# A change to a kernel

A Trainium2 kernel in raw Bass. Each change is traced through the code before it is run; then its result is given, and at the end why.

## The inputs

From the reference program:

~~~python
D_MODEL = 1024
BATCH = 1
SEQ = 512
DEPTH = 1
DEC_BATCH = 8
DEC_SEQ = 8
PAST_LEN = 4096
PAGE_SIZE = 128
N_META = 16
D_LRU = 1024
LRU_BLOCKS = 16
LRU_BW = D_LRU // LRU_BLOCKS
LRU_CONV = 4
LRU_C = 8.0
ML_HEADS = 4
D_ML = 1024
ML_DH = D_ML // ML_HEADS
MLSTM_CHUNK = 64
D_FF = 2816
FFN_CONV = 3
N_IN = D_LRU + 4 * D_ML + 2 * ML_HEADS + 2 * D_MODEL
EPS = 1e-6
kernel_name = "hawk_mlstm_parallel_gated_convffn_step"
~~~

The reference program's inputs, by name, type and shape:

~~~text
x_prompt: float32 [1, 512, 1024]
x_sample: float32 [8, 8, 1024]
state_lru_conv: float32 [1, 8, 3, 1024]
state_lru_h: float32 [1, 8, 1024]
state_mlstm_C: float32 [1, 8, 4, 256, 256]
state_mlstm_n: float32 [1, 8, 4, 256]
state_mlstm_m: float32 [1, 8, 4]
state_ffn_conv: float32 [1, 8, 2, 5632]
meta_tokens: float32 [16, 1024]
norm1_g: float32 [1, 1024]
w_in: float32 [1, 1024, 7176]
b_in: float32 [1, 7176]
lru_conv_w: float32 [1, 4, 1024]
lru_conv_b: float32 [1, 1024]
lru_w_r: float32 [1, 16, 64, 64]
lru_b_r: float32 [1, 1024]
lru_w_i: float32 [1, 16, 64, 64]
lru_b_i: float32 [1, 1024]
lru_lambda: float32 [1, 1024]
mlstm_head_g: float32 [1, 1024]
w_branch_a: float32 [1, 1024, 1024]
w_branch_b: float32 [1, 1024, 1024]
w_out: float32 [1, 1024, 1024]
norm2_g: float32 [1, 1024]
w_up: float32 [1, 1024, 5632]
ffn_conv_w: float32 [1, 3, 5632]
ffn_conv_b: float32 [1, 5632]
w_down: float32 [1, 2816, 1024]
final_g: float32 [1024]
~~~

## The kernel

This version passes the check below. Parts that the changes do not touch are left out, as marked.

~~~python
import numpy as np
import concourse.bass as bass
from concourse import mybir
from contextlib import ExitStack
F32 = mybir.dt.float32
F32R = mybir.dt.float32r
ALU = mybir.AluOpType
ACT = mybir.ActivationFunctionType
AX = mybir.AxisListType
ds = bass.ds
D = 1024
P = 128
KT = D // P
SEQ, META = 512, 16
TP = SEQ + META
NB, LS = 8, 8
T = TP + NB * LS
# ... lines 18 to 21 left out
TT = -(-T // P)
LAST = T - (TT - 1) * P
# ... lines 24 to 27 left out
FF = 2816
UPT = 2 * FF // P
HK = FF // P // 2
# ... lines 31 to 35 left out
D_MAX = 1.0e22
COL_I = D + 4 * D
COL_F = COL_I + HEADS
COL_GA = COL_F + HEADS
# ... lines 40 to 52 stand in the diff
B_WB = B_GB + 8
B_OUT = B_WB + 8
B_FFN = B_OUT + 8
B_HALF = 2 * HK + 8
B_END = B_FFN + 2 * B_HALF
# ... lines 58 to 97 left out
TW = TT * P
# ... lines 99 to 103 left out
def z_of_keys(kappa):
    h, j = divmod(kappa, NKW)
    return NZ * h + (j + 1 if j < TT else TT + 4 * (j - TT + 1))
T_WB = T_NEXT
# ... lines 108 to 114 stand in the diff
US0 = UP0 + SEQ
UG = FW - 1 + LS
UW_F = US0 + UG * NS
CV_N = SEQ + UG * NB
FFN_SLOTS = 4
def ffn_tile(h, idx):
    return T_FFN + B_HALF * h + idx
def ffn_bank(n):
    h, idx = divmod(n, B_HALF)
# ... lines 124 to 132 left out
class Chain:
    def __init__(self, eng, sem):
        self.eng, self.sem, self.base, self.n = eng, sem, 0, 0
# ... lines 136 to 139 left out
    def wait(self):
        self.eng.wait_ge(self.sem, self.base + self.n)
    def link(self, ins):
        self(ins)
        self.wait()
# ... lines 145 to 159 left out
def flat(ap):
    return ap.rearrange("p o t -> p (o t)")
def hybrid_layer(nc, a, o):
    w_in, b_in = a["w_in"][0], a["b_in"][0]
    ctx = ExitStack()
    with ctx:
        base = 16512
        def sb(name, shape, off, dt=F32):
            return nc.alloc_sbuf_tensor_at(name, shape, dt, offset=base + off)
        def sem(name):
            return ctx.enter_context(nc.semaphore(name))
        o_a = 6 * SLOT
        o_c = o_a + 16 * TB
        o_b = o_c + 8 * TB
        o_h = o_b + 8 * TB
        o_p = o_h + 85568
# ... lines 176 to 186 left out
        resid = sb("resid", [P, 8, T], o_b)
# ... lines 188 to 230 left out
        end = [SLOT * n + 4 * D for n in range(6)]
# ... lines 232 to 236 left out
        mask = sb("mask", [P, 2, P], end[5])
        gbs = sb("sig_gb", [P, 8, T], o_h)
        mh = sb("mh", [P, 8, T], o_h + SB, F32R)
        ml = sb("ml", [P, 8, T], o_h + SB + 8 * TB, F32R)
# ... lines 241 to 247 stand in the diff
        up = sb("up", [P, 2, UW_F], r)
# ... lines 249 to 259 stand in the diff
            if i % 3 == 0:
                return whi3[:, :], wlo3[:, :]
# ... lines 262 to 268 stand in the diff
        ones = sb("ones", [P, P], r + 512)
        wt = [sb("w_t0", [P, TW], r + 1024), wt1]
        gq = sb("gate_rows", [P, TW], r + 1024 + 4 * TW)
        r += 1024 + 8 * TW
        nst = sb("n_state", [P, NS, 8], r)
        misc = sb("misc", [P, 256], r + 288)
        cp = [cp0, sb("c_prompt1", [P, 2, VW], r + 1312)]
# ... lines 276 to 282 stand in the diff
        gT = misc[:, 208:208 + 4 * TT]
        guard = misc[:, 228:228 + 4 * TT]
        nss, ng, rtok = misc[:, 144:149], misc[:, 152:157], misc[:, 160:165]
        wsum = misc[:, 168:170]
        ntmp = misc[:, 172:172 + 2 * NB].rearrange("p (b i) -> p b i", i=2)
        adram = nc.dram_tensor("decay_rows", [HEADS, TW], F32, kind="Internal").ap()
        edram = nc.dram_tensor("inter_rows", [HEADS, T], F32, kind="Internal").ap()
        ring = ctx.enter_context(nc.psum_tensor("ring", [P, 2, 2, 512], F32))
        bank = ctx.enter_context(nc.psum_tensor("bank", [P, 4, 512], F32))
        wide = [ring[:, s].rearrange("p h t -> p (h t)") for s in range(2)]
# ... lines 293 to 300 left out
        def bank2(s):
            return bank[:, 2 * s:2 * s + 2].rearrange("p h t -> p (h t)")
        def of(z, t0=0, t1=T):
            return z[:, BEGIN + t0:BEGIN + t1]
        def halves(m0):
            return (m0, HALF), (HALF, T)
        def turned(name, h):
            if h:
                return wide[TILES[name, h] % 2]
            return bank2(1 if name == "ltok" else 0)
# ... lines 311 to 317 stand in the diff
        x_in = [sem(f"x_in{i}") for i in range(TT)]
        rows_in = [sem("rows_in0"), sem("rows_in1")]
        gate_rows_in, x2_in = sem("gate_in"), sem("x2_in")
        const_done, gate_zero, x_scaled, xn_hi = (
# ... lines 322 to 333 left out
        cp_out = sem("cp_out")
# ... lines 335 to 347 left out
        res_done, res_evicted, fc_done, fc_evicted = (
            sem("res_done"), sem("res_evicted"), sem("fc_done"), sem("fc_evicted"))
        hb_hi, hb_lo, m_done, m_hi, m_lo = (
            sem("hb_hi"), sem("hb_lo"), sem("m_done"), sem("m_hi"), sem("m_lo"))
        sq_sum = sem("sq_sum")
        xsq_done, ssum_done, x2_hi, x2_lo, frms, rbc_done = (
            sem("xsq_done"), sem("ssum_done"), sem("x2_hi"), sem("x2_lo"),
# ... lines 355 to 364 stand in the diff
        block = ctx.enter_context(nc.Block())
        @block.sync
        def _(sp):
            def kview(w, kt_):
                return w.rearrange("(k p) m -> p k m", p=P)
            def load(b, slot, src, c0, k0=0, kn=KT):
# ... lines 371 to 382 left out
            def load_x(dst, sems):
                sp.dma_start(dst[0:META, 0], meta).then_inc(sems[0], 16)
                sp.dma_start(dst[META:P, 0], xp[0:P - META]).then_inc(sems[0], 16)
                for i in range(1, TT - 1):
                    sp.dma_start(dst[:, i], xp[P * i - META:P * i - META + P]).then_inc(sems[i], 16)
                sp.dma_start(dst[0:TAIL, TT - 1], xp[SEQ - TAIL:SEQ]).then_inc(sems[TT - 1], 16)
                sp.dma_start(dst[TAIL:LAST, TT - 1], xs).then_inc(sems[TT - 1], 16)
            load_x(x_tok, x_in)
            def params(arrived, group):
                for rtile, r0, src in group:
                    sp.dma_start(rows[r0:r0 + src.shape[0], rtile], src).then_inc(arrived, 16)
            sp.wait_ge(gate_zero, 1)
            g0 = stage[:, 0, 0:D].rearrange("p (k m) -> p k m", m=P)
            for c0, at in ((COL_I, 0), (COL_F, 32)):
                sp.dma_start(g0[:, :, at:at + HEADS],
                             w_in.rearrange("(k p) m -> p k m", p=P)[:, :, c0:c0 + HEADS]
# ... lines 399 to 405 stand in the diff
                    (6, 0, a["state_lru_conv"][0, 4:8].rearrange("b j (f c) -> (b j f) c", c=P))))
            sp.dma_start(rows[0:2 * UPT, 7:7 + NB],
                         a["state_ffn_conv"][0].rearrange("b j (f c) -> (j f) b c", c=P)).then_inc(rows_in[1], 16)
# ... lines 409 to 446 left out
            sp.dma_start(o["p_lru_conv"][0, 0], conv_out[0:3, :]).then_inc(lru_out, 16)
            sp.dma_start(o["s_lru_conv"][0].rearrange("b j c -> (b j) c"), conv_out[3:27, :]).then_inc(lru_out, 16)
            sp.dma_start(o["p_lru_h"].rearrange("l b (f c) -> (l b f) c", c=P), h_out[0:8, :]).then_inc(lru_out, 16)
            sp.dma_start(o["s_lru_h"].rearrange("l b (f c) -> (l b f) c", c=P), h_out[8:72, :]).then_inc(lru_out, 16)
# ... lines 451 to 460 left out
            def c_load(h, idx):
# ... lines 462 to 465 left out
                if h + 1 < HEADS and idx >= 6:
                    sp.wait_ge(tile_done, TILES["ltok", h + 1] + 1)
# ... lines 468 to 473 left out
            def spread_load(h):
# ... lines 475 to 477 left out
                sp.dma_start(wt[s][:, :], adram[h:h + 1, :].to_broadcast([P, TW])).then_inc(a_in[s], 16)
                sp.dma_start(ebcs[s][:, :], edram[h:h + 1, :].to_broadcast([P, T])).then_inc(eg_in[s], 16)
# ... lines 480 to 487 left out
            sp.wait_ge(lru_out, 64)
            sp.wait_ge(tile_done, T_WA + 8)
            spread_load(1)
            sp.dma_start(o["p_mlstm_m"][0].rearrange("b h -> h b"), mout[:, 0:1]).then_inc(m_out, 16)
            with nc.allow_non_contiguous_dma(reason="32 single values"):
                sp.dma_start(o["s_mlstm_m"][0].rearrange("b h -> h b"), mout[:, 1:NS]).then_inc(m_out, 16)
# ... lines 494 to 502 left out
            for h in range(HEADS):
# ... lines 504 to 511 left out
                sp.dma_start(o["p_mlstm_C"][0, 0, h].rearrange("(i p) v -> p i v", p=P), cp[h % 2][:, :, 0:DH]
                             ).then_inc(cp_out, 16)
# ... lines 514 to 529 left out
            sp.wait_ge(cp_out, 16 * HEADS)
# ... lines 531 to 539 left out
            sp.dma_start(o["p_mlstm_n"].rearrange("l b h (i p) -> (l b h i) p", p=P), n_rows[0:8, :]).then_inc(n_out, 16)
            sp.dma_start(o["s_mlstm_n"].rearrange("l b h (i p) -> (l b h i) p", p=P), n_rows[8:72, :]).then_inc(n_out, 16)
            stream(B_OUT, a["w_out"][0], 0)
            for h in range(2):
                b0 = B_FFN + B_HALF * h
                with sp.Fori(0, HK) as i:
                    for j in range(2):
                        b = b0 + 2 * i + j
# ... lines 548 to 569 stand in the diff
                            down(i, j)
# ... lines 571 to 581 stand in the diff
                    sp.dma_start(yp[P * i - META:P * i - META + P], y[:, i]).then_inc(y_out, 16)
# ... lines 583 to 589 stand in the diff
        def _(pool):
            st = Chain(pool, pool_step)
            pool.memset(stage[:, 0, 0:D], 0.0).then_inc(gate_zero, 1)
            st.link(pool.memset(ident[:, :], 0.0))
            st.link(pool.memset(mask[:, :, :], 0.0))
            st.link(pool.memset(misc[:, :], 1.0))
            st.wait()
            st.link(pool.memset(eps, EPS))
            pool.memset(ones[:, :], 1.0).then_inc(const_done, 1)
            pool.wait_ge(const_done, 1)
            st.link(pool.affine_select(out=ident[:, :], in_=ident[:, :], compare_op=ALU.not_equal, fill=1.0, base=0,
# ... lines 601 to 603 left out
            st.wait()
# ... lines 605 to 611 left out
            st.wait()
            for j in range(1, 4):
                st(pool.memset(mask[2 * PAIR * j:2 * PAIR * j + PAIR, 1, :], NEG))
            st.wait()
# ... lines 616 to 618 left out
            st.wait()
            pool.memset(misc[:, 200:201], 0.0).then_inc(const_done, 1)
# ... lines 621 to 628 left out
            w_, l_ = gate_weight()
            pool.wait_ge(w_hi, 1)
            pool.tensor_tensor(l_[:, 0:D], stage[:, 0, 0:D], w_[:, 0:D].bitcast(F32), ALU.subtract).then_inc(w_lo, 1)
# ... lines 632 to 637 left out
            st.wait()
# ... lines 639 to 643 left out
            for i in range(2 * B_HALF):
                b, n = B_FFN + i, D if i % B_HALF < 2 * HK else HK * P
                w_, l_ = ffn_weight(i)
# ... lines 647 to 650 left out
        def _(act):
            st = Chain(act, act_step)
            def hi(b, slot, n, t, loaded):
                act.wait_ge(w_loaded[slot], loaded)
                if t is not None:
                    act.wait_ge(tile_done, t)
                act.activation(whi[:, slot, 0:n], stage[:, slot, 0:n], ACT.Copy).then_inc(w_hi, 1)
# ... lines 658 to 661 left out
            def evict(t, out, in_, func, **kw_):
                act.wait_ge(tile_evicted, t)
                act.wait_ge(tile_done, t + 1)
# ... lines 665 to 677 left out
            for i in range(TT):
# ... lines 679 to 687 left out
                act.activation(rms[0:n, i:i + 1], ss[0:n, i:i + 1], ACT.Sqrt, scale=1.0 / D,
                               bias=eps[0:n]).then_inc(rms_done, 1)
# ... lines 690 to 766 left out
            def evict_u(g):
                t = T_U + g
                z = bank2(1) if g == 0 else wide[t % 2]
                bias = cols[:, C_BIN + g:C_BIN + g + 1]
# ... lines 771 to 782 left out
            def project(n):
# ... lines 784 to 793 left out
                bias = cols[:, C_BIN + 8 * (part + 1) + 2 * h + j:][:, 0:1]
# ... lines 795 to 885 left out
            act.wait_ge(tile_done, T_WB)
# ... lines 887 to 890 left out
            def wb_pair(i, residual):
                for j in range(2):
# ... lines 893 to 897 left out
                    act.activation(flat(mh[:, ds(f, 1), M0:]), flat(merged[:, ds(f, 1), M0:]), ACT.Copy).then_inc(m_hi, 1)
# ... lines 899 to 906 left out
            act.activation(n_rows[:, :], by[0:72, 0:P], ACT.Copy).then_inc(n_ready, 1)
# ... lines 908 to 911 left out
            def ffn_hi(i):
                b, n = B_FFN + i, D if i % B_HALF < 2 * HK else HK * P
                act.wait_ge(w_loaded[b % 2], loads_of(b))
                if i:
                    act.wait_ge(tile_done, T_FFN + i - 2)
                act.activation(ffn_weight(i)[0][:, 0:n], stage[:, b % 2, 0:n], ACT.Copy).then_inc(w_hi, 1)
            def out_pair(i, final=False):
                for j in range(2):
# ... lines 920 to 927 left out
                    act.activation(flat(xh[:, ds(f, 1), M0:]), flat(resid[:, ds(f, 1), M0:]), ACT.Copy,
                                   scale=cols[:, ds(f + C_N2, 1)]).then_inc(x2_hi, 1)
                    act.activation(xsq[:, j, M0:], flat(resid[:, ds(f, 1), M0:]), ACT.Square).then_inc(xsq_done, 1)
# ... lines 931 to 933 left out
            def rms_root():
                act.wait_ge(ssum_done, 1)
                act.activation(rbc[:, M0:], of(bank2(0), M0), ACT.Sqrt, scale=1.0 / D, bias=eps).then_inc(frms, 1)
            rms_root()
            ffn_hi(2)
            for h in range(2):
                i0 = B_HALF * h
# ... lines 941 to 943 left out
                def product_hi(k_):
                    act.wait_ge(prod_done, HK * h + k_ + 1)
                    act.activation(gh[:, k_], pr[:, :], ACT.Copy).then_inc(g_hi, 1)
                for k_ in range(HK):
                    if h or k_:
                        ffn_hi(i0 + 2 * k_ + 2)
                    if k_:
                        gelu(k_ - 1)
                    ffn_hi(i0 + 2 * k_ + 3)
# ... lines 953 to 955 left out
                ffn_hi(i0 + 2 * HK + 2)
                product_hi(HK - 1)
                if h == 0:
# ... lines 959 to 985 stand in the diff
            stt, ts, tt, cpy = dve.scalar_tensor_tensor, dve.tensor_scalar, dve.tensor_tensor, dve.tensor_copy
            def mul_add(out, in0, scalar, in1, op0=ALU.mult, op1=ALU.add):
                return stt(out=out, in0=in0, scalar=scalar, in1=in1, op0=op0, op1=op1)
            for i in (1, 3):
# ... lines 990 to 993 left out
                stt(out=sq_tok[1][:, :], in0=x_tok[:, i], scalar=1.0, in1=x_tok[:, i], op0=ALU.mult, op1=ALU.mult,
                    accum_out=ss[:, i:i + 1]).then_inc(x_sq, 1)
                for i_ in (i - 1, i) if i == 1 else (2, 3, 4):
                    n = P if i_ < TT - 1 else LAST
                    dve.wait_ge(rms_done, i_ + 1)
                    st.link(dve.reciprocal(rms[0:n, i_:i_ + 1], rms[0:n, i_:i_ + 1]))
                    ts(x_tok[0:n, i_], x_tok[0:n, i_], rms[0:n, i_:i_ + 1], None, ALU.mult).then_inc(x_scaled, 1)
# ... lines 1001 to 1024 left out
            def lru_rates():
                L_ = cols[:, C_LAM:C_LAM + 8]
                mul_add(lam[0], L_, -1.0, L_, ALU.mult, ALU.max).then_inc(lam_abs, 1)
# ... lines 1028 to 1032 left out
                ts(negc, lam[4], -LRU_C, None, ALU.mult).then_inc(negc_ready, 1)
                st(cpy(nst[:, 1:NS, :], cols[:, C_NS:C_NS + 64].rearrange("p (b n) -> p b n", n=8)))
            def conv(f):
                dve.wait_ge(tile_evicted, T_U + 1 + f)
                if f == 0:
                    st.wait()
# ... lines 1039 to 1044 left out
                mul_add(uc[:, f], u[:, f, LW - 1:UW], w[LW - 1], uc[:, f]).then_inc(conv_done, 1)
            sam = slice(TP, T)
            def first(ap):
# ... lines 1048 to 1050 left out
            def lru_square(p):
# ... lines 1052 to 1057 left out
                st.wait()
                mul_add(t_[:, :], rg[:, :], 1.0, t_[:, :], ALU.add, ALU.mult).then_inc(lru_q, 1)
# ... lines 1060 to 1070 left out
            def lru_lo(p):
                dve.wait_ge(lru_hi, p + 1)
                st.wait()
                x, rest = uc[:, p], cols[:, C_LC[0]:C_LC[0] + NB * LS]
# ... lines 1075 to 1191 left out
            for h in range(HEADS):
# ... lines 1193 to 1217 left out
                for c in range(TT):
# ... lines 1219 to 1268 left out
                    st.wait()
# ... lines 1270 to 1277 left out
                    mul_add(rtok, nss, 1.0 / DH, ng, ALU.mult, ALU.add).then_inc(var_done, 1)
# ... lines 1279 to 1282 left out
                    for i in range(TT):
                        ts(nt[:, i, 0:DH], nt[:, i, 0:DH], rtok[:, i:i + 1], None, ALU.mult).then_inc(nt_scaled, 1)
# ... lines 1285 to 1289 left out
                    for j in range(2):
# ... lines 1291 to 1296 left out
                        st.wait()
# ... lines 1298 to 1304 left out
            tt(wlo[:, b % 2, 0:D], stage[:, b % 2, 0:D], whi[:, b % 2, 0:D].bitcast(F32), ALU.subtract).then_inc(w_lo, 1)
            def wb_pair(i):
                for j in range(2):
                    f, t = 2 * i + j, T_WB + 2 * i + j
                    g_, m_ = gbs[:, ds(f, 1), M0:], merged[:, ds(f, 1), M0:]
                    dve.wait_ge(tile_done, t + 1)
                    dve.wait_ge(tile_evicted, t)
                    tt(flat(g_), of(wide[(T_WB + j) % 2], M0), flat(g_), ALU.mult).then_inc(tile_evicted, 1)
                    dve.wait_ge(tile_evicted, t + 1)
                    tt(flat(m_), flat(m_), flat(g_), ALU.add).then_inc(m_done, 1)
# ... lines 1315 to 1319 left out
            dve.wait_ge(cp_out, 16 * HEADS)
            with dve.Fori(0, 4) as i:
                wb_pair(i)
            dve.wait_ge(tile_evicted, T_OUT)
            dve.wait_ge(res_evicted, 8)
            def out_pair(i):
                for j in range(2):
                    f, t = 2 * i + j, T_OUT + 2 * i + j
                    r_ = resid[:, ds(f, 1), M0:]
                    dve.wait_ge(tile_done, t + 1)
                    tt(flat(r_), of(wide[(T_OUT + j) % 2], M0), flat(r_), ALU.add).then_inc(tile_evicted, 1)
                    dve.wait_ge(x2_hi, f + 1)
                    mul_add(flat(xl[:, ds(f, 1), M0:]), flat(r_), cols[:, ds(f + C_N2, 1)],
                            flat(xh[:, ds(f, 1), M0:]).bitcast(F32), ALU.mult, ALU.subtract).then_inc(x2_lo, 1)
                    dve.wait_ge(xsq_done, f + 1)
                    st.wait()
                    st(tt(rbc[:, M0:], rbc[:, M0:], xsq[:, j, M0:], ALU.add))
            st(dve.memset(rbc[:, :], 0.0))
            st.loop(0, 4, 2, out_pair)
            st.wait()
            dve.memset(misc[:, 204:205], 0.0).then_inc(sq_sum, 1)
# ... lines 1341 to 1346 stand in the diff
                    idx = 2 * k_ + j
                    t, ft = ffn_tile(h, idx), k_ + HK * h + UPT // 2 * j
                    z, U = ffn_out(B_HALF * h + idx), up[:, j]
                    dve.wait_ge(tile_done, t + 1)
                    st(tt(grouped(U[:, US0:UW_F - UG], UG)[:, :, FW - 1:], grouped(of(z, TP), LS),
                          grouped(rbc[:, TP:T], LS), ALU.mult))
                    tt(U[:, 0:US0], of(z, M0, TP), rbc[:, M0:TP], ALU.mult).then_inc(tile_evicted, 1)
                    st(cpy(grouped(U[:, US0:UW_F - UG], UG)[:, :, 0:FW - 1], hist[:, :, ft:ft + UPT + 1:UPT]))
                    dve.wait_ge(tile_evicted, t + 1)
                    st(cpy(flast[:, ft].rearrange("p (b l) -> p b l", l=2),
                           grouped(U[:, US0 - 2:UW_F - 2], UG)[:, :, 0:2]))
                    st.wait()
                def conv(k_, j):
                    ft = k_ + HK * h + UPT // 2 * j
                    U, c_ = up[:, j], cv[:, j, 0:CV_N]
                    w = [cols[:, C_FCW[m] + ft:C_FCW[m] + ft + 1] for m in range(FW)]
                    bias = cols[:, C_FCB + ft:C_FCB + ft + 1]
# ... lines 1364 to 1370 left out
                def product(k_):
# ... lines 1372 to 1374 left out
                    st.wait()
                    st(tt(grouped(pr[:, SEQ:TD], LS), grouped(cv[:, 0, US0:US0 + UG * NB], UG)[:, :, 0:LS],
                          grouped(cv[:, 1, US0:US0 + UG * NB], UG)[:, :, 0:LS], ALU.mult))
                    tt(pr[:, 0:SEQ], cv[:, 0, 0:SEQ], cv[:, 1, 0:SEQ], ALU.mult).then_inc(prod_done, 1)
                def product_lo(k_):
                    dve.wait_ge(g_hi, HK * h + k_ + 1)
                    tt(gl[:, k_], pr[:, :], gh[:, k_].bitcast(F32), ALU.subtract).then_inc(g_lo, 1)
                if h:
                    dve.wait_ge(tile_done, T_FFN + B_HALF)
                for k_ in range(HK):
                    evict_up(k_, 0)
                    if k_:
                        product(k_ - 1)
                        st.wait()
                        dve.wait_ge(prod_done, HK * h + k_)
                    conv(k_, 0)
                    if k_:
                        product_lo(k_ - 1)
                    evict_up(k_, 1)
                    conv(k_, 1)
# ... lines 1395 to 1410 stand in the diff
                if not isinstance(t, int) or t >= 2:
                    pe.wait_ge(tile_evicted, t - 1)
            def split_product(z, slot, kn, xh_, xl_, wait_k=None, ks=None, weight=None, m0=0):
                wh, wl = weight or (whi[:, slot], wlo[:, slot])
                for kk in ks or range(kn):
                    if wait_k:
                        wait_k(kk)
                    for m, (w, x) in enumerate(((wh, xh_), (wh, xl_), (wl, xh_))):
                        for t0, t1 in halves(m0):
                            last = pe.matmul(of(z, t0, t1), w[:, kk * P:kk * P + P], x[:, kk, t0:t1],
                                             start=kk == 0 and m == 0, stop=kk == kn - 1 and m == 2)
                return last
            def gemm(b, t, bslot, tslot, kn, xh_, xl_, wait_k=None, m0=M0):
                pe.wait_ge(w_lo, b + 1)
                begin(t)
                split_product(wide[tslot], bslot, kn, xh_, xl_, wait_k, m0=m0).then_inc(tile_done, 1)
            pe.wait_ge(const_done, 2)
            def row_transposes(t, m0, m1):
# ... lines 1429 to 1432 left out
                last.then_inc(tile_done, 1)
            pe.wait_ge(rows_in[0], 16 * 11)
            row_transposes(T_COLS, *COL_GROUPS[0])
            pe.wait_ge(x_scaled, TT)
            def token_transposes(dst, f, src):
                for i in range(TT):
                    n = P if i < TT - 1 else LAST
                    last = pe.transpose(dst[:, P * i:P * i + n], src[0:n, i, P * f:P * f + P], ident[0:n, 0:n])
                return last
            def gate_step(kk):
                pe.wait_ge(w_lo, 1)
                pe.wait_ge(tile_evicted, T_XN + kk + 1)
                return split_product(bank2(0), 0, KT, xh, xl, ks=[kk], weight=gate_weight())
            def first_step(kk):
                pe.wait_ge(w_lo, 2)
                return split_product(bank2(1), 1, KT, xh, xl, ks=[kk])
            for f in range(8):
                begin(T_XN + f)
                token_transposes(wide[(T_XN + f) % 2], f, x_tok).then_inc(tile_done, 1)
                if f >= 3:
# ... lines 1453 to 1459 stand in the diff
            row_transposes(T_COLS2 + 1, *COL_GROUPS[2])
            gate_step(6)
            gate_step(7).then_inc(tile_done, 1)
            for kk in (5, 6):
                first_step(kk)
            first_step(7).then_inc(tile_done, 1)
            def lru_gates(p):
# ... lines 1467 to 1481 left out
                for hf in range(2):
                    c_ = slice(UH * hf, UH * hf + UH)
                    for g, k_, m_ in ((0, A, A), (0, B, B), (1, A, B), (1, B, A)):
                        x_ = us[p % 2][k_, c_] if g else uc[k_, p, c_]
# ... lines 1486 to 1492 left out
            def fill(h, n, ks=range(KT)):
# ... lines 1494 to 1502 left out
                if ks[-1] == KT - 1:
                    last.then_inc(tile_done, 1)
# ... lines 1505 to 1513 left out
            def k_tokens(h):
# ... lines 1515 to 1519 left out
                tokens(turned("ktok", h), k[h % 2], range(4)).then_inc(tile_done, 1)
            def v_tokens(h):
                if h:
                    begin(TILES["vtok", h])
                    tokens(turned("vtok", h), vf, range(4)).then_inc(tile_done, 1)
# ... lines 1525 to 1530 left out
                tokens(turned("ltok", h), vf, [4], DH).then_inc(tile_done, 1)
# ... lines 1532 to 1558 left out
            for h in range(HEADS):
# ... lines 1560 to 1564 left out
                def score(c):
# ... lines 1566 to 1570 left out
                    for jj in range(2):
                        last = pe.matmul(X(n), chunk(k[s], jj, c), q[s][:, jj, P * c:P * c + P] if c < 4 else windows(q[s][:, jj, P * c:T]), start=jj == 0, stop=jj == 1,
                                         skip_group_check=True)
                    last.then_inc(scores, 1)
                def values(c):
# ... lines 1576 to 1613 left out
                    for ii in range(2):
                        pe.matmul(Y(n)[:, DH:VW], qn[:, ii, :], ones[:, 0:1], start=False, stop=False,
                                  skip_group_check=True)
# ... lines 1617 to 1625 left out
                    def outers(g):
                        kappa = NKW * h + TT + g
                        pe.wait_ge(kw_done, kappa + 1)
                        for ii in range(2):
                            for j in range(4):
                                rows_ = slice(32 * j, 32 * j + 32)
                                lz = pe.matmul(bank[:, j, DH * ii:DH * ii + DH], kw[kappa % 3][rows_, P * ii:P * ii + P],
                                               vt[s][rows_, c, 0:DH], start=True, stop=True, tile_position=(32 * j, 0),
                                               skip_group_check=True)
# ... lines 1635 to 1674 left out
            pe.transpose(by[0:72, 0:P], nst[:, :, :].rearrange("p b n -> p (b n)"), ident[:, :]).then_inc(n_turned, 1)
            for f in range(2, 8):
# ... lines 1677 to 1682 left out
                for e in range(2 if f >= 4 else 0):
# ... lines 1684 to 1686 left out
                    token_transposes(bank2(e), n, x_tok2).then_inc(res_done, 1)
# ... lines 1688 to 1699 left out
            def ffn_begin(n):
# ... lines 1701 to 1704 left out
                elif ffn_bank(n) < 2:
                    pe.wait_ge(tile_evicted, T_FFN + n - 1)
# ... lines 1707 to 1718 left out
            for h in range(2):
                n0 = B_HALF * h
                for idx in range(2 * HK):
                    ffn_begin(n0 + idx)
                    ffn_steps(n0 + idx, KT, xh, xl, range(KT), x2_arrived if n0 + idx == 0 else None
                              ).then_inc(tile_done, 1)
                d0 = n0 + 2 * HK
                def arrived(kk):
                    pe.wait_ge(g_lo, HK * h + kk + 1)
                def down_steps(m, ks, wait_k=None):
                    return ffn_steps(d0 + m, HK, gh, gl, ks, wait_k, META, META)
                for m in range(2):
                    ffn_begin(d0 + m)
                    down_steps(m, range(HK - 1), None if m else arrived)
                for m in range(2):
                    down_steps(m, [HK - 1], None if m else arrived).then_inc(tile_done, 1)
# ... lines 1735 to 1760 stand in the diff
        "w_out", "norm2_g", "w_up", "ffn_conv_w", "ffn_conv_b", "w_down", "final_g"]
_OUTS = [("y_prompt", (1, SEQ, D)), ("y_sample", (NB, LS, D)),
         ("p_lru_conv", (1, 1, 3, D)), ("p_lru_h", (1, 1, D)), ("p_mlstm_C", (1, 1, HEADS, DH, DH)),
         ("p_mlstm_n", (1, 1, HEADS, DH)), ("p_mlstm_m", (1, 1, HEADS)), ("p_ffn_conv", (1, 1, 2, 2 * FF)),
         ("s_lru_conv", (1, NB, 3, D)), ("s_lru_h", (1, NB, D)), ("s_mlstm_C", (1, NB, HEADS, DH, DH)),
         ("s_mlstm_n", (1, NB, HEADS, DH)), ("s_mlstm_m", (1, NB, HEADS)), ("s_ffn_conv", (1, NB, 2, 2 * FF))]
# ... lines 1767 to 1780 left out
~~~

## The check

Each version is built for the chip and then run in the instruction-level simulator with its race detector on. The run must end, and the outputs must be finite and agree with the reference within bounds. A version can fail by a data race, a semaphore race, a deadlock, NaN or inf, wrong values, a read of memory that it has not written, or a refusal by the build. The simulator fills memory that was never written with NaN and refuses most reads of bytes that still belong to an earlier tile. The race detector takes semaphore waits and drains, with what follows from them, as order. Queue order serves between TensorE's matmuls and transposes, except in the row-tile case below; on another engine it does not order a compute instruction's write after an earlier compute instruction's read, whatever the distance. It also counts as data races, when nothing orders them, two engines on one PSUM bank and 32-partition quadrant, reads included; two matmuls from different row tiles of one tiling mode into one bank and quadrant; and two Pool instructions in which different Q7 cores both read or both write the same 16 partitions, the cores being counted from each operand's start partition. A wait on an engine's compute instruction covers its earlier compute instructions. Most reads of SBUF or PSUM bytes last written under another tensor's name are refused, padding included.

## Change 1, to the kernel above

~~~diff
--- before.py
+++ after.py
@@ -40,13 +40,13 @@
 COL_GB = COL_GA + D
 C_N1, C_N2, C_BIN, C_BGA, C_BGB, C_CW, C_CB, C_BR, C_BI = 0, 8, 16, 56, 64, 72, 104, 112, 120
 C_LAM, C_HG, C_H0 = 128, 136, 144
-C_NS, C_FCB = 256, 320
+C_NS, C_FCB, C_FG = 256, 320, 364
 C_FCW = (384, 384 + UPT, 512)
 C_LC = (640, 768)
 C_FC = 896
 NROW = 15
 COL_GROUPS = ((0, 2), (2, 9), (9, NROW))
-ROWS = [128, 80, 108, 88, 44, 96, 96] + [88] * 8
+ROWS = [128, 80, 116, 88, 44, 96, 96] + [88] * 8
 B_GATE, B_U, B_GA, B_HEAD0, B_WA = 0, 1, 9, 17, 25
 B_HEAD = B_WA
 B_GB = B_HEAD + 8 * HEADS
@@ -108,7 +108,8 @@
 T_OUT = T_WB + 8
 T_FFN = T_OUT + 8
 T_FIN = T_FFN + 2 * B_HALF
-FC = -(-UPT // KT)
+FC_SET = P // 18
+FC = -(-UPT // FC_SET)
 TB = 4 * T
 SLOT = 4 * HK * P
 UP0 = FW - 1
@@ -241,7 +242,7 @@
         x_tok2 = sb("x_tok2", [P, TT, D], o_h + SB + 16 * TB)
         xsq = sb("x_sq", [P, 2, T], o_c)
         rbc = sb("rstd", [P, T], o_c + 2 * TB)
-        fout = sb("f_out", [18, 2, D], o_c + 3 * TB)
+        fout = sb("f_out", [18 * FC_SET, FC, P], o_c + 3 * TB)
         gh = sb("gh", [P, HK, TD], o_h, F32R)
         gl = sb("gl", [P, HK, TD], o_h + HK * TB, F32R)
         r = o_h + 2 * HK * TB
@@ -249,11 +250,10 @@
         cv = sb("conv", [P, 2, CV_N + 4], r + 8 * UW_F)
         r += 8 * UW_F + 8 * (CV_N + 4)
         flast = sb("f_last", [P, UPT, 18], r)
-        fgb = sb("final_g_b", [P, D], r + 72 * UPT)
         pr = sb("product", [P, TD], o_c + 3 * TB + 8 * D)
         whi3 = sb("whi_third", [P, HK * P], o_p - 2 * SLOT, F32R)
         wlo3 = sb("wlo_third", [P, HK * P], o_p - SLOT, F32R)
-        assert r + 72 * UPT + 4 * D <= o_p - 2 * SLOT
+        assert r + 72 * UPT <= o_p - 2 * SLOT
         def gate_weight():
             return whi3[:, :], wlo3[:, :]
         def ffn_weight(i):
@@ -262,7 +262,8 @@
             s = (B_FFN + i % 3 - 1) % 2
             return whi[:, s], wlo[:, s]
         y = sb("y", [P, TT, D], o_h)
-        fsq = sb("fin_sq", [P, D], o_h + 4 * TT * D)
+        fsq = [sb("fin_sum", [P, TW], o_a), sb("fin_sq0", [P, TW], o_a + 4 * TW), sb("fin_sq1", [P, TW], o_a + 8 * TW)]
+        facc, f7 = fsq[0], sb("fin_last", [P, TW], o_a + 12 * TW)
         cols = sb("cols", [P, NROW * P], o_p)
         r = o_p + 512 * NROW
         ident = sb("ident", [P, P], r)
@@ -276,7 +277,7 @@
         ss, rms, eps, one = misc[:, 0:5], misc[:, 8:13], misc[:, 16:17], misc[:, 17:18]
         qb, negc = misc[:, 24:32], misc[:, 32:40]
         lam = [misc[:, 40 + 8 * n:48 + 8 * n] for n in range(6)]
-        ssf, rmsf = misc[:, 96:101], misc[:, 104:109]
+        rmsf = misc[:, 104:109]
         gbias = misc[0:HEADS, 112:114]
         mst = misc[0:HEADS, 120:128]
         mout = misc[0:HEADS, 128:137]
@@ -311,7 +312,10 @@
         def ffn_out(n):
             s = ffn_bank(n)
             return wide[(T_FFN + s) % 2] if s < 2 else bank2(s - 2)
-        final = [*wide, bank2(0), bank2(1)]
+        late_ring = [wide[(T_FFN + m) % 2] for m in range(2)]
+        final = [bank2(0), bank2(1), late_ring[1], late_ring[0], bank2(0)]
+        fsum = late_ring[0][:, 0:2], late_ring[0][:, 512:512 + TT - 2]
+        CUT = 2 * P
         w_loaded = [sem("w_loaded0"), sem("w_loaded1")]
         w_hi, w_lo = sem("w_hi"), sem("w_lo")
         tile_done, tile_evicted = sem("tile_done"), sem("tile_evicted")
@@ -355,10 +359,12 @@
             sem("frms"), sem("rbc_done"))
         gate_conv, gelu_done, prod_done, g_hi, g_lo = (
             sem("gate_conv"), sem("gelu_done"), sem("prod_done"), sem("g_hi"), sem("g_lo"))
-        fin_rms = sem("fin_rms")
-        fg_in = sem("fg_in")
+        fin_sq, fin_acc, fin_gain, fin_first, fin_last, fin_sum, fin_root, fin_rms, fin_turned = (
+            sem("fin_sq"), sem("fin_acc"), sem("fin_gain"), sem("fin_first"), sem("fin_last"), sem("fin_sum"),
+            sem("fin_root"), sem("fin_rms"), sem("fin_turned"))
+        y_act, y_dve = sem("y_act"), sem("y_dve")
         y_out = sem("y_out")
-        lru_out, n_out, m_out, f_out = sem("lru_out"), sem("n_out"), sem("m_out"), [sem("f_out0"), sem("f_out1")]
+        lru_out, n_out, m_out, f_out = sem("lru_out"), sem("n_out"), sem("m_out"), sem("f_out")
         act_step, dve_step, pool_step = sem("act_step"), sem("dve_step"), sem("pool_step")
         def aview(ap):
             return ap.rearrange("(r c) -> r c", c=P)
@@ -399,7 +405,7 @@
                              ).then_inc(w_loaded[0], 16)
             load(1, 1, w_in, slice(0, P))
             params(rows_in[1], ((2, 0, a["state_mlstm_n"][0].rearrange("b h (i c) -> (b h i) c", c=P)),
-                    (2, 64, aview(a["ffn_conv_b"][0])),
+                    (2, 64, aview(a["ffn_conv_b"][0])), (2, 108, aview(a["final_g"])),
                     (3, 0, a["ffn_conv_w"][0, 0:2].rearrange("j (f c) -> (j f) c", c=P)),
                     (4, 0, aview(a["ffn_conv_w"][0, 2])),
                     (5, 0, a["state_lru_conv"][0, 0:4].rearrange("b j (f c) -> (b j f) c", c=P)),
@@ -548,22 +554,20 @@
                         sp.wait_ge(w_lo, b - 1)
                         load(b, (b0 + j) % 2, a["w_up"][0], ds(FF * j + P * (HK * h) + P * i, P))
                 if h == 0:
-                    sp.wait_ge(tile_evicted, T_OUT + 8)
-                    sp.dma_start(fgb[:, :], a["final_g"].rearrange("(o d) -> o d", o=1).to_broadcast([P, D])
-                                 ).then_inc(fg_in, 16)
                     sp.wait_ge(n_out, 32)
                 b1 = b0 + 2 * HK
                 def down(i, j):
                     b = b1 + 2 * i + j
                     sp.wait_ge(w_lo, b - 1)
                     load(b, (b1 + j) % 2, a["w_down"][0], ds(256 * i + 128 * j, P), HK * h, HK)
-                def fc_store(n):
-                    sp.wait_ge(fc_evicted, n + 1)
-                    w_ = min(D, 2 * FF - D * n)
-                    sp.dma_start(o["p_ffn_conv"][0, 0, :, D * n:D * n + w_], fout[0:2, n % 2, 0:w_]
-                                 ).then_inc(f_out[n % 2], 16)
-                    sp.dma_start(o["s_ffn_conv"][0].rearrange("b j c -> (b j) c")[:, D * n:D * n + w_],
-                                 fout[2:18, n % 2, 0:w_]).then_inc(f_out[n % 2], 16)
+                def fc_store(j):
+                    def blocks(rows_):
+                        c = rows_.rearrange("r (ft c) -> r ft c", c=P)
+                        return c[:, j:UPT:FC_SET]
+                    n, r0 = len(range(j, UPT, FC_SET)), 18 * j
+                    sp.dma_start(blocks(o["p_ffn_conv"][0, 0]), fout[r0:r0 + 2, 0:n]).then_inc(f_out, 16)
+                    sp.dma_start(blocks(o["s_ffn_conv"][0].rearrange("b j c -> (b j) c")), fout[r0 + 2:r0 + 18, 0:n]
+                                 ).then_inc(f_out, 16)
                 if h == 0:
                     with sp.Fori(0, 4) as i:
                         for j in range(2):
@@ -571,11 +575,13 @@
                 else:
                     for m in range(8):
                         down(m // 2, m % 2)
-                    for n in range(FC):
-                        fc_store(n)
+                    sp.wait_ge(fc_evicted, 1)
+                    for j in range(FC_SET):
+                        fc_store(j)
             yp, ys = o["y_prompt"][0], o["y_sample"].rearrange("b l d -> (b l) d")
             for i in range(TT):
-                sp.wait_ge(tile_evicted, T_FIN + i + 1)
+                sp.wait_ge(y_act, i + 1)
+                sp.wait_ge(y_dve, i + 1)
                 if i == 0:
                     sp.dma_start(yp[0:P - META], y[META:P, 0]).then_inc(y_out, 16)
                 elif i < TT - 1:
@@ -583,7 +589,7 @@
                 else:
                     sp.dma_start(yp[SEQ - TAIL:SEQ], y[0:TAIL, i]).then_inc(y_out, 16)
                     sp.dma_start(ys, y[TAIL:LAST, i]).then_inc(y_out, 16)
-            for s, n in ((lru_out, 4), (m_out, 2), (cp_out, 4), (n_out, 2), (f_out[0], 6), (f_out[1], 6),
+            for s, n in ((lru_out, 4), (m_out, 2), (cp_out, 4), (n_out, 2), (f_out, 2 * FC_SET),
                          (y_out, 6)):
                 sp.wait_ge(s, 16 * n)
         @block.gpsimd
@@ -959,27 +965,51 @@
                     for i in range(2 * HK + 3, B_HALF + 2):
                         ffn_hi(i)
                 else:
+                    def square(m):
+                        act.wait_ge(tile_evicted, ffn_tile(1, 2 * HK + m) + 1)
+                        if m >= 3:
+                            act.wait_ge(fin_acc, m - 2)
+                        act.activation((facc if m == 0 else fsq[1 + m % 2])[:, META:T], resid[:, m, META:], ACT.Square
+                                       ).then_inc(fin_sq, 1)
+                        act.wait_ge(fin_sq, m + 1)
+                        act.activation(resid[:, m, META:], resid[:, m, META:], ACT.Copy,
+                                       scale=cols[:, C_FG + m:C_FG + m + 1]).then_inc(fin_gain, 1)
                     ffn_hi(i0 + 2 * HK + 3)
                     ffn_hi(i0 + 2 * HK + 4)
-                    for n in range(FC):
-                        if n < 3:
-                            ffn_hi(i0 + 2 * HK + 5 + n)
-                        w_ = min(D, 2 * FF - D * n)
-                        if n >= 2:
-                            act.wait_ge(f_out[n % 2], 32 * (n // 2))
-                        act.wait_ge(fc_done, n + 1)
-                        act.activation(fout[:, n % 2, 0:w_], bank2(n % 2)[0:18, 0:w_], ACT.Copy).then_inc(fc_evicted, 1)
+                    square(0)
+                    square(1)
+                    ffn_hi(i0 + 2 * HK + 5)
+                    full = UPT // FC_SET
+                    rest = 18 * (UPT - FC_SET * full)
+                    act.wait_ge(fc_done, 1)
+                    st(act.activation(flat(fout[:, 0:full]), bank2(0)[0:18 * FC_SET, 0:P * full], ACT.Copy))
+                    st.wait()
+                    act.activation(fout[0:rest, full], bank2(0)[0:rest, P * full:P * full + P], ACT.Copy
+                                   ).then_inc(fc_evicted, 1)
+                    square(2)
+                    ffn_hi(i0 + 2 * HK + 6)
+                    square(3)
+                    ffn_hi(i0 + 2 * HK + 7)
+                    for m in range(4, 7):
+                        square(m)
             act.activation(misc[:, 205:206], eps, ACT.Sqrt)
+            act.wait_ge(fin_acc, 5)
+            for n, (t0, t1) in enumerate(((META, CUT), (CUT, T))):
+                act.wait_ge(fin_first, n + 1)
+                act.activation(fsq[2][:, t0:t1], resid[:, 7, t0:t1], ACT.Square).then_inc(fin_sq, 1)
+            def root(n):
+                i0, i1 = (0, 2) if n == 0 else (2, TT)
+                act.wait_ge(fin_sum, n + 1)
+                act.activation(rmsf[:, i0:i1], fsum[n], ACT.Sqrt, scale=1.0 / D, bias=eps).then_inc(fin_root, 1)
+            root(0)
             for i in range(TT):
-                n, t = P if i < TT - 1 else LAST, T_FIN + i
-                act.wait_ge(tile_done, t + 1)
-                if i:
-                    st.wait()
-                st(act.activation(fsq[0:n, :], final[i % 4][0:n, :], ACT.Square,
-                                  accum_out=ssf[0:n, i:i + 1]))
-                st.wait()
-                act.activation(rmsf[0:n, i:i + 1], ssf[0:n, i:i + 1], ACT.Sqrt, scale=1.0 / D, bias=eps[0:n]
-                               ).then_inc(fin_rms, 1)
+                n = P if i < TT - 1 else LAST
+                if i == 1:
+                    root(1)
+                act.wait_ge(fin_rms, 1 if i < 2 else 2)
+                act.wait_ge(fin_turned, i + 1)
+                act.activation(y[0:n, i, 0:512], final[i][0:n, 0:512], ACT.Copy, scale=rmsf[0:n, i:i + 1]
+                               ).then_inc(y_act, 1)
         @block.vector
         def _(dve):
             st = Chain(dve, dve_step)
@@ -1341,6 +1371,11 @@
             dve.wait_ge(frms, 1)
             dve.reciprocal(rbc[:, M0:], rbc[:, M0:]).then_inc(rbc_done, 1)
             dve.wait_ge(rbc_done, 1)
+            def accumulate(m):
+                dve.wait_ge(fin_sq, m + 1)
+                if m > 1:
+                    dve.wait_ge(fin_acc, m - 1)
+                tt(facc[:, META:T], facc[:, META:T], fsq[1 + m % 2][:, META:T], ALU.add).then_inc(fin_acc, 1)
             hist = cols[:, C_FC:C_FC + P * NB].rearrange("p (b c) -> p b c", c=P)
             for h in range(2):
                 def evict_up(k_, j):
@@ -1395,16 +1430,36 @@
                 product(HK - 1)
                 product_lo(HK - 1)
                 for m in range(8):
-                    t, r_ = ffn_tile(h, 2 * HK + m), resid[:, m, META:]
+                    t, r_, z = ffn_tile(h, 2 * HK + m), resid[:, m, META:], ffn_out(B_HALF * h + 2 * HK + m)
                     dve.wait_ge(tile_done, t + 1)
-                    tt(r_, of(ffn_out(B_HALF * h + 2 * HK + m), META), r_, ALU.add).then_inc(tile_evicted, 1)
-            dve.wait_ge(fg_in, 16)
+                    if h and m == 7:
+                        break
+                    tt(r_, of(z, META), r_, ALU.add).then_inc(tile_evicted, 1)
+                    if h and m == 0:
+                        for b_ in (facc, fsq[2], f7):
+                            st(dve.memset(b_[:, 0:META], 0.0))
+                            st(dve.memset(b_[:, T:TW], 0.0))
+                        st.wait()
+                    if h and m >= 2:
+                        accumulate(m - 1)
+            accumulate(6)
+            for t0, t1 in ((META, CUT), (CUT, T)):
+                tt(resid[:, 7, t0:t1], of(z, t0, t1), resid[:, 7, t0:t1], ALU.add).then_inc(fin_first, 1)
+            for n, (t0, t1) in enumerate(((META, CUT), (CUT, T))):
+                dve.wait_ge(fin_first, n + 1)
+                ts(f7[:, t0:t1], resid[:, 7, t0:t1], cols[:, C_FG + 7:C_FG + 8], None, ALU.mult).then_inc(fin_last, 1)
+            def inverse(n):
+                i0, i1 = (0, 2) if n == 0 else (2, TT)
+                dve.wait_ge(fin_root, n + 1)
+                dve.reciprocal(rmsf[:, i0:i1], rmsf[:, i0:i1]).then_inc(fin_rms, 1)
+            inverse(0)
             for i in range(TT):
-                n, t = P if i < TT - 1 else LAST, T_FIN + i
-                dve.wait_ge(fin_rms, i + 1)
-                st.link(dve.reciprocal(rmsf[0:n, i:i + 1], rmsf[0:n, i:i + 1]))
-                mul_add(y[0:n, i], final[i % 4][0:n, :], rmsf[0:n, i:i + 1], fgb[0:n, :], ALU.mult, ALU.mult
-                        ).then_inc(tile_evicted, 1)
+                n = P if i < TT - 1 else LAST
+                if i == 2:
+                    inverse(1)
+                dve.wait_ge(fin_rms, 1 if i < 2 else 2)
+                dve.wait_ge(fin_turned, i + 1)
+                ts(y[0:n, i, 512:], final[i][0:n, 512:], rmsf[0:n, i:i + 1], None, ALU.mult).then_inc(y_dve, 1)
         @block.tensor
         def _(pe):
             def begin(t):
@@ -1453,7 +1508,7 @@
                     gate_step(f - 3)
                 if f >= 4:
                     first_step(f - 4)
-            pe.wait_ge(rows_in[1], 16 * 7)
+            pe.wait_ge(rows_in[1], 16 * 8)
             row_transposes(T_COLS2, *COL_GROUPS[1])
             gate_step(5)
             first_step(4)
@@ -1735,26 +1790,46 @@
                 for m in range(2, 8):
                     ffn_begin(d0 + m)
                     down_steps(m, range(HK)).then_inc(tile_done, 1)
-                    if h:
-                        n = m - 2
-                        if n >= 2:
-                            pe.wait_ge(fc_evicted, n - 1)
-                        else:
-                            pe.wait_ge(tile_evicted, T_FFN + d0 + n + 1)
-                        for ft in range(8 * n, min(8 * n + 8, UPT)):
-                            last = pe.transpose(bank2(n % 2)[0:18, P * (ft - 8 * n):P * (ft - 8 * n) + P],
-                                                flast[:, ft, :], ident[:, :])
+                    if h and m == 2:
+                        pe.wait_ge(tile_evicted, T_FFN + d0 + 1)
+                        for n in range(FC):
+                            ft, w_ = FC_SET * n, 18 * min(FC_SET, UPT - FC_SET * n)
+                            last = pe.transpose(bank2(0)[0:w_, P * n:P * n + P],
+                                                flast[:, ft:ft + w_ // 18].rearrange("p f r -> p (f r)"), ident[:, :])
                         last.then_inc(fc_done, 1)
-            pe.wait_ge(tile_evicted, T_FIN)
-            for i in range(TT):
-                n, t = P if i < TT - 1 else LAST, T_FIN + i
-                if i >= 4:
-                    pe.wait_ge(tile_evicted, t - 3)
-                elif i == 2:
-                    pe.wait_ge(fc_evicted, FC)
-                for f in range(8):
-                    last = pe.transpose(final[i % 4][0:n, P * f:P * f + P], resid[:, f, P * i:P * i + n], ident[:, :])
-                last.then_inc(tile_done, 1)
+            def sums(buf, tiles, first):
+                for i in tiles:
+                    z = fsum[0][:, i:i + 1] if i < 2 else fsum[1][:, i - 2:i - 1]
+                    last = pe.matmul(z, buf[:, P * i:P * i + P], ones[:, 0:1], start=first and i in (0, 2),
+                                     stop=not first, skip_group_check=True)
+                return last
+            def turns(i, fs):
+                n = P if i < TT - 1 else LAST
+                for f in fs:
+                    x_ = f7[:, P * i:P * i + n] if f == 7 else resid[:, f, P * i:P * i + n]
+                    last = pe.transpose(final[i][0:n, P * f:P * f + P], x_, ident[:, :])
+                return last
+            pe.wait_ge(fin_acc, 6)
+            pe.wait_ge(tile_evicted, ffn_tile(1, 2 * HK + 6) + 1)
+            sums(facc, range(TT), True)
+            pe.wait_ge(fin_gain, 7)
+            pe.wait_ge(fc_evicted, 1)
+            turns(0, range(7))
+            pe.wait_ge(fin_sq, 8)
+            sums(fsq[2], range(2), False).then_inc(fin_sum, 1)
+            pe.wait_ge(fin_last, 1)
+            turns(0, [7]).then_inc(fin_turned, 1)
+            pe.wait_ge(fin_sq, 9)
+            sums(fsq[2], range(2, TT), False).then_inc(fin_sum, 1)
+            turns(1, range(8)).then_inc(fin_turned, 1)
+            pe.wait_ge(fin_first, 2)
+            pe.wait_ge(fin_last, 2)
+            turns(2, range(8)).then_inc(fin_turned, 1)
+            pe.wait_ge(fin_root, 2)
+            turns(3, range(8)).then_inc(fin_turned, 1)
+            pe.wait_ge(y_act, 1)
+            pe.wait_ge(y_dve, 1)
+            turns(4, range(8)).then_inc(fin_turned, 1)
 _INS = ["x_prompt", "x_sample", "state_lru_conv", "state_lru_h", "state_mlstm_C", "state_mlstm_n",
         "state_mlstm_m", "state_ffn_conv", "meta_tokens", "norm1_g", "w_in", "b_in", "lru_conv_w", "lru_conv_b",
         "lru_w_r", "lru_b_r", "lru_w_i", "lru_b_i", "lru_lambda", "mlstm_head_g", "w_branch_a", "w_branch_b",
~~~

### Trace

1. The hunks, in order.
- `C_FG = 364`; `ROWS[2]` 108 → 116; `FC_SET = 7`, `FC = 7` (`UPT = 44`).
- `fout` becomes [126, 7, 128]; `fgb` and `ssf` go; `fsq[0..2]` and `f7` are four [P, TW] tensors at `o_a`.
- `final` is five entries; `fsum` is two slices of `late_ring[0]`; `CUT = 256`.
- New semaphores `fin_*` (except `fin_rms`, which was there before), `y_act`, `y_dve`; a single `f_out`.
- SP: one more parameter load, a new `fc_store`, new waits for the `y` stores.
- ACT: `square`, one `fout` eviction, `root`, copies of `y[..., 0:512]`.
- DVE: `accumulate`, memsets, tile 7 evicted in two parts, `f7`, `inverse`, `y[..., 512:]`.
- PE: `rows_in[1]` wait 7 → 8 loads, grouped `flast` transposes, `sums`, `turns`.

2. Constants: T = 592, TT = 5, LAST = 80, TW = 640, HK = 11, B_HALF = 30, TB = 2368. `final_g` is 8 rows at 108..115 of row tile 2, so columns 256 + 108 = 364 match `C_FG`. The group on `rows_in[1]` now holds tiles 2, 2, 2, 3, 4, 5, 6 plus the `state_ffn_conv` DMA: 8, which agrees with `16 * 8`.

3. Space and names. The four new tensors take 16 · 640 = 10240 bytes of the 16 · TB = 37888 at `o_a`. `fout` takes 3584 bytes from `o_c + 7104`, ending before `pr` at `o_c + 7104 + 8192`. The earlier owner of `o_a` is declared in lines left out. The first writes are `square(0)`, behind `tile_evicted` of down tile 0 of h = 1, and the memsets after that eviction; all up-projection matmuls precede that tile in the PE queue.

4. `fout` and its stores. `full = 6`, `rest = 36`. PE writes block n at columns 128n with 126 rows for n < 6 and 36 rows for n = 6; row is 18·f + r for `ft = 7n + f`. `fc_store(j)` reads rows 18j..18j+17, blocks `0:n`, with n = 7 for j = 0, 1 (ft 42, 43) and 6 otherwise. Block 6 is read only on rows 0..35, which are written. There are 14 DMAs, and the final wait is `2 * FC_SET` = 14. The old wait on `f_out` goes with the double buffer. The PE wait `T_FFN + d0 + 1` is the old n = 0 value for `bank2(0)`.

5. Does the square/accumulate chain order its buffers? `fin_sq` takes m + 1 after `square(m)`, m = 0..6, then 8 and 9. `square(1)` writes `fsq[2]`, `square(2)` `fsq[1]`, `square(3)` `fsq[2]` after `fin_acc >= 1`, which is `accumulate(1)`, the reader. `square(6)` waits 4, `accumulate(4)`, the last reader of `fsq[1]`. The tile-7 squares wait `fin_acc >= 5`, the last DVE reader of `fsq[2]`. The in-place gain waits `fin_sq, m + 1` on its own engine. The memsets touch columns 0:16 and 592:640, disjoint from ACT's 16:592, and `st.wait()` precedes `accumulate(1)`, so `fin_acc >= 6` carries them to PE.

6. A cycle? `accumulate(m - 1)` follows eviction m and needs `square(m - 1)`, which needs eviction m − 1. ACT issues `ffn_hi` for down tiles 3, 4 before `square(0)`, 5 before `square(2)`, 6 before `square(3)`, 7 before `square(4)`. `ffn_hi` for tile 7 waits on `tile_done` of tile 5 only. `fc_done` comes after tile 2 on PE, needing weights already issued. In the tail, `root(0)` needs `fin_sq >= 8` via PE; `root(1)` follows ACT's `y` tile 0, which needs `inverse(0)` and `fin_turned >= 1`; `turns(3)` needs `fin_root >= 2`; `turns(4)` needs both `y` halves of tile 0. Each need is issued earlier than its waiter, so the chain runs through.

7. PSUM banks. The body of `ffn_bank` is left out. By `ffn_out`, slot s < 2 is `late_ring[s]`. The wait on tile 6's eviction before `sums` and on `fin_first, 2` before `turns(2)` fit tile 6 in `late_ring[0]` and tile 7 in `late_ring[1]`. `fsum[0]` and `fsum[1]` lie in separate banks of `late_ring[0]`, each with `start` on its first matmul only (i = 0, i = 2), on disjoint columns; the Trainium skill, "PSUM — Partial Sum Buffer", gives this as the idiom that works. `root(0)` reads the first bank after its last matmul; later sums go to the second bank. `turns(3)` overwrites both after `fin_root >= 2`. ACT reads columns 0:512 and DVE 512:1024 of `final[i]`, different banks. `turns(0)` into `bank2(0)` waits `fc_evicted`, and `turns(4)` waits `y_act`, `y_dve`.

8. Does every `turns` call wait for its inputs? Features 0..6 are covered by `fin_gain >= 7`. Feature 7 is read from `f7`, written by DVE in two instructions: n = 0 writes columns 16:256 (`fin_last` = 1), n = 1 writes 256:592 (`fin_last` = 2). `turns(0, [7])` reads 0:128 after `fin_last, 1`. `turns(1, range(8))` reads 128:256, inside the first part, since CUT = 256. `turns(2)` reads 256:384 after `fin_last, 2`. Sums on tiles 0, 1 read `fsq[2]` 0:256 after 8; tiles 2..4 read 256:640 after 9. ACT's square and DVE's `ts` only read `resid[:, 7]`, each after `fin_first, n + 1`. `turns(0)` reads `resid[:, f, 0:128]` as the old final loop did; columns 0:16 come from the earlier residual eviction, in lines left out, with `out_pair`'s add on top from `M0` on.

9. `rmsf`. `root(1)` writes columns 2:5 on all 128 partitions; tile 4's rows 80..127 sum memset zeros, giving sqrt(eps), finite. `inverse(1)` rewrites 2:5 after `fin_root >= 2`, while ACT reads column 1 only. Both engines wait `fin_rms` before using the scalar, DVE on its own increment. Meta tokens get 1/sqrt(eps), and `y[0:META, 0]` is not stored.

10. `y` lies at `o_h`, 20480 bytes over `gh` (11 rows, wider than that if TD = 576). Writers wait `fin_turned`, a PE increment after all down matmuls. The stores wait both `y_act` and `y_dve`. Is `gh` last written by ACT and read by DVE in order? ACT's write of `y` follows PE matmuls that waited on `g_lo`, which followed `g_hi`. The removed `fgb` load took a `tile_evicted` wait on SP that guarded only `fgb`. Each new semaphore has one incrementing engine; `f_out` is waited only at its full 224.

11. Legality. Engine operands start at partition 0; the odd starts 18j belong to DMAs. Transposes take [128, 126] fp32 with contiguous free data and land within a bank (128n..128n+128). ACT's read of 768 columns spans two banks, within the 4K PSUM free size in the Trainium skill, "ScalarE: Activation LUTs". Strided DRAM slices keep 128-element runs.

12. Weighing. No unordered access, cycle or unwritten read shows in the printed lines. The values equal residual · gain · rstd, with squares taken before the gain. The riskiest new accesses are `sums` into `late_ring[0]`, closed by `pe.wait_ge(tile_evicted, ffn_tile(1, 2 * HK + 6) + 1)` given the bank map that is left out, and `turns(1)` reading `f7`, closed by `pe.wait_ge(fin_last, 1)`. A pass is expected; a PSUM race through the unseen map is the main residual risk.

Verdict before the run: it passes the check (chance of passing: 72 in 100).

### Result

The version passed the check. It also gave the right result on a Trainium2 chip.

## Why change 1 passed

A near version failed with a data race:

~~~text
PsumBankConflict: PSUM bank conflict (core 0): Activation READ(ring) and the earlier PE WRITE(ring) both use PSUM bank 2, partitions 0-31, and nothing orders them: the earlier instruction is PE instruction #7654 and engine Activation is only synchronized with PE instructions through #7650.
Prior Instruction I-12460 :  PE Matmult out=[dt.float32@ring_set+1028:[[2048, 128], [1, 1]]] in=[dt.float32@ones_127_set:[[128, 128], [1, 1]], dt.float32@fin_sq1_123_set+512:[[640, 128], [1, 128]]] start_tensor_calc=False stop_tensor_calc=True tile_size=(128, 128) tile_position=(0, 0)  update:S[fin_sum]++1
[cut]
~~~

From that version to this one:

~~~diff
--- before.py
+++ after.py
@@ -315,5 +315,5 @@
         late_ring = [wide[(T_FFN + m) % 2] for m in range(2)]
         final = [bank2(0), bank2(1), late_ring[1], late_ring[0], bank2(0)]
-        fsum = late_ring[0][:, 0:TT]
+        fsum = late_ring[0][:, 0:2], late_ring[0][:, 512:512 + TT - 2]
         CUT = 2 * P
         w_loaded = [sem("w_loaded0"), sem("w_loaded1")]
@@ -1001,5 +1001,5 @@
                 i0, i1 = (0, 2) if n == 0 else (2, TT)
                 act.wait_ge(fin_sum, n + 1)
-                act.activation(rmsf[:, i0:i1], fsum[:, i0:i1], ACT.Sqrt, scale=1.0 / D, bias=eps).then_inc(fin_root, 1)
+                act.activation(rmsf[:, i0:i1], fsum[n], ACT.Sqrt, scale=1.0 / D, bias=eps).then_inc(fin_root, 1)
             root(0)
             for i in range(TT):
@@ -1800,5 +1800,6 @@
             def sums(buf, tiles, first):
                 for i in tiles:
-                    last = pe.matmul(fsum[:, i:i + 1], buf[:, P * i:P * i + P], ones[:, 0:1], start=first and i == 0,
+                    z = fsum[0][:, i:i + 1] if i < 2 else fsum[1][:, i - 2:i - 1]
+                    last = pe.matmul(z, buf[:, P * i:P * i + P], ones[:, 0:1], start=first and i in (0, 2),
                                      stop=not first, skip_group_check=True)
                 return last
~~~

The tightest place is the pair of token-sum groups in `late_ring[0]`. ACT's `root(0)` reads the sums of tiles 0 and 1 after `act.wait_ge(fin_sum, n + 1)` with n = 0. PE does not wait for that read. After `turns(0, [7])` and `pe.wait_ge(fin_sq, 9)` it issues `sums(fsq[2], range(2, TT), False)`.

In the near version `fsum = late_ring[0][:, 0:TT]` put all five columns in one bank. The message names PE's matmul I-12460: it reads `fin_sq1` at +512, which is tile 4 (128 · 4), and writes `ring` at +1028, which is 1024 + 4, column 4 of bank 2. It increments `fin_sum`. The Activation read is `root(0)`, which is ordered only after the first `fin_sum` increment. `root(1)` waits for this matmul's own increment, and the copy of `y` tile 3 waits for a later PE instruction. The numbers in the message fit: from #7650, the tile 1 sum, one transpose and three sums lead to #7654.

The rule comes from the Trainium skill, "PSUM — Partial Sum Buffer": two engines on one bank and quadrant collide even on disjoint columns, with an error and wrong data on trn2. The check counts the same.

The line `fsum = late_ring[0][:, 0:2], late_ring[0][:, 512:512 + TT - 2]` moves tiles 2 to 4 to the next bank, 512 fp32 columns on. `start=first and i in (0, 2)` gives each bank its own first matmul. `pe.wait_ge(fin_root, 2)` keeps `turns(3)` off both banks until both roots are done.

The trace in hindsight. Step 7 decided it: "`root(0)` reads the first bank after its last matmul; later sums go to the second bank." That is the access the near version's message names. Step 6 has one false count: `ffn_hi` for down tile 7 waits for `tile_done >= T_FFN + i - 2`, and tile t raises `tile_done` to t + 1, so it waits on down tile 4, not tile 5. That wait is met earlier, so the finding of no cycle stands. The other steps hold on recount. Step 12 ranked the first `sums` into `late_ring[0]` and `turns(1)` as riskiest, and did not name this read among them.

Steps 3, 7, 8 and 10 rested on left-out lines or a guess: the earlier owner of `o_a`, the body of `ffn_bank`, the first writer of `resid` columns 0:16, and TD = 576. The pass settles that the checker found no race through the bank map and no read under another tensor's name. The right result on the chip is a separate run.

To carry over. When a change reads one part of a PSUM result on ScalarE or VectorE while TensorE still writes another part, check that the two parts lie in different banks or quadrants; different columns of one bank are not enough. A group moved to its own bank needs `start` on its own first matmul where that bank's `has_written` bits may still be set over old data that is not zero.
